# A change to a kernel

A Trainium2 kernel in Tile. Each change is traced through the code before it is run; then its result is given, and at the end why.

## The inputs

From the reference program:

~~~python
D_MODEL = 1024
BATCH = 1
SEQ = 256
DEPTH = 2
CHUNK = 64
Q_BLOCK = 128
HEAD_DIM = 64
N_BRANCHES = 4
BRANCH_WIDTH = 4 * HEAD_DIM
DIFF_HEADS = 4
DIFF_DH = HEAD_DIM // 2
CHUNK_HEADS = 4
BAND_PREV = 8
REL_CLIP = 128
MLA_HEADS = 4
MLA_Q_LORA = D_MODEL // 4
MLA_KV_LORA = D_MODEL // 8
MLA_NOPE = HEAD_DIM
MLA_ROPE = HEAD_DIM // 2
MLA_V = HEAD_DIM
ROPE_BASE = 10000.0
FOX_HEADS = 4
T5_BUCKETS = 32
T5_MAX_DIST = 128
N_GROUPS = 4
EXPERTS_PER_GROUP = 8
N_EXPERTS = N_GROUPS * EXPERTS_PER_GROUP
TOP_K = 2
D_EXPERT = D_MODEL // 2
MOE_BLOCK = 256
DEEPNORM_ALPHA = (2 * DEPTH) ** 0.25
DEEPNORM_BETA = (8 * DEPTH) ** -0.25
NORM_EPS = 1e-5
NEG_INF = -1e30
IN_SPLITS = (
    DIFF_HEADS * HEAD_DIM, DIFF_HEADS * HEAD_DIM, DIFF_HEADS * HEAD_DIM,
    CHUNK_HEADS * HEAD_DIM, CHUNK_HEADS * HEAD_DIM, CHUNK_HEADS * HEAD_DIM,
    MLA_Q_LORA, MLA_KV_LORA, MLA_ROPE,
    FOX_HEADS * HEAD_DIM, FOX_HEADS * HEAD_DIM, FOX_HEADS * HEAD_DIM, FOX_HEADS,
)
~~~

The reference program's inputs, by name, type and shape:

~~~text
x: float32 [1, 256, 1024]
ln_in_g: float32 [1024]
ln_in_b: float32 [1024]
t5_table: float32 [32, 4]
w_in: float32 [2, 1024, 2724]
b_forget: float32 [2, 4]
diff_lambda: float32 [2, 4, 32]
diff_norm_g: float32 [2, 64]
chunk_rel_bias: float32 [2, 257, 4]
mla_q_norm_g: float32 [2, 256]
mla_kv_norm_g: float32 [2, 128]
mla_w_uq: float32 [2, 256, 384]
mla_w_ukv: float32 [2, 128, 512]
w_gate: float32 [2, 4, 1024, 1024]
b_gate: float32 [2, 4, 1024]
w_branch: float32 [2, 4, 256, 1024]
w_out: float32 [2, 1024, 1024]
ln1_g: float32 [2, 1024]
ln1_b: float32 [2, 1024]
router_group_w: float32 [2, 1024, 4]
router_group_b: float32 [2, 4]
router_expert_w: float32 [2, 1024, 32]
router_expert_b: float32 [2, 32]
expert_w1: float32 [2, 32, 1024, 512]
expert_w3: float32 [2, 32, 1024, 512]
expert_w2: float32 [2, 32, 512, 1024]
ln2_g: float32 [2, 1024]
ln2_b: float32 [2, 1024]
~~~

## The kernel

This version passes the check below. Parts that the changes do not touch are left out, as marked.

~~~python
import math
import numpy as np
import concourse.bass as bass
import concourse.tile as tile
from concourse import mybir
from concourse.bass import ds
F32 = mybir.dt.float32
I32 = mybir.dt.int32
AF = mybir.ActivationFunctionType
OP = mybir.AluOpType
AX = mybir.AxisListType
L, S, D = 2, 256, 1024
DIN = 2724
NE, FE = 32, 512
C = 64
ALPHA = (2 * L) ** 0.25
EPS = 1e-5
NEG = -1e30
F32R = mybir.dt.float32r
RING, LATE, LATER = 4, 3, 3
STAGE, GT = 2, 2
ORDER = (2, 3, 0, 1)
T5_BUCKETS, T5_MAX = 32, 128
def t5_bucket(rel):
    nb = T5_BUCKETS // 2
    max_exact = nb // 2
    n = np.abs(rel)
    nf = np.maximum(n, 1).astype(np.float32)
    large = max_exact + (np.log(nf / np.float32(max_exact)) / np.float32(math.log(T5_MAX / max_exact))
                         * np.float32(nb - max_exact)).astype(np.int32)
    return np.where(rel > 0, nb, 0) + np.where(n < max_exact, n, np.minimum(large, nb - 1))
_C = {}
# ... lines 33 to 52 left out
def pack(parts):
    off = 0
    for k, a in parts.items():
        _C[k] = (off, a.shape[1])
        off += a.shape[1]
    return np.concatenate(list(parts.values()), 1)
def rsqrt(nc, pool, v, n):
    b = pool.tile([128, n], I32, name="rs_b")
    y = pool.tile([128, n], F32, name="rs_y")
    a = pool.tile([128, n], F32, name="rs_a")
    vh = pool.tile([128, n], F32, name="rs_v")
# ... lines 64 to 66 left out
    for _ in range(3):
        if n == 1:
            nc.vector.scalar_tensor_tensor(a, y, y, vh, op0=OP.mult, op1=OP.mult)
        else:
            nc.vector.tensor_tensor(a, y, y, op=OP.mult)
            nc.vector.tensor_tensor(a, a, vh, op=OP.mult)
        nc.vector.scalar_tensor_tensor(y, a, 1.5, y, op0=OP.add, op1=OP.mult)
    return y
class Ring:
    def __init__(self, jobs):
        self.jobs, self.tiles, self.home, self.slots, self.next = jobs, {}, {}, [], 0
    def add(self, pool, n, late=None):
        self.slots += [(pool, late)] * n
        self.fill()
    def remove(self, pool):
        self.slots = [s for s in self.slots if s[0] is not pool]
    def fill(self):
        while self.next < len(self.jobs):
            key, job = self.jobs[self.next]
            slot = next((s for s in self.slots if s[1] is None or key[:2] in [(s[1], w) for w in ("w1", "w3", "w2")]), None)
            if slot is None:
                return
            self.slots.remove(slot)
            self.home[key] = slot
            self.tiles[key] = slot[0].tile([128, 4096], F32, name="wslot")
            job(self.tiles[key])
            self.next += 1
    def __getitem__(self, key):
        return self.tiles[key]
    def free(self, *keys):
        for key in keys:
            del self.tiles[key]
            self.slots.append(self.home.pop(key))
        self.fill()
def program(tc, I, out):
# ... lines 102 to 104 left out
    PS = bass.MemoryType.PSUM
    const = ctx.enter_context(tc.tile_pool(name="const", bufs=1))
    ringp = ctx.enter_context(tc.tile_pool(name="ring", bufs=RING))
    small = ctx.enter_context(tc.tile_pool(name="small", bufs=2))
    def pool_(**kw):
        return tc.tile_pool(reuse_waits="tile", **kw)
    def bcast(src, n):
        return bass.AP(tensor=src.tensor, offset=src.offset, ap=[[0, 128], [1, n]])
    def load_gb(i, pool, tags, queue=nc.gpsimd, **kw):
        gb = []
        for j, tag in enumerate(tags):
            t = pool.tile([128, 2 * D // len(tags)], F32, name="gb", tag=tag, **kw)
            n = t.shape[1]
            queue.dma_start(t, bcast(I["lnrows"][i, n * j:n * j + n], n))
            gb += [t[:, c:c + 512] for c in range(0, n, 512)]
        return gb[:2], gb[2:]
    h = const.tile([128, 2, D], F32, name="h")
    nc.sync.dma_start(h[:, 0], I["x"][0:128])
    nc.scalar.dma_start(h[:, 1], I["x"][128:256])
    cp = const.tile([128, I["params"].shape[1]], F32, name="cp")
    first = sum(_C["ln0"])
    nc.gpsimd.dma_start(cp[:, :first], I["params"][:, :first])
    nc.scalar.dma_start(cp[:, first:], I["params"][:, first:])
    def K(name):
        o, n = _C[name]
        return cp[:, o:o + n]
    ident, uinc, ustr = K("ident"), K("uinc"), K("ustr")
    ones = const.tile([128, 128], F32, name="ones")
# ... lines 133 to 135 left out
    def cols(src, *ranges):
        def job(t):
            n = sum(b - a for a, b in ranges)
            tv = t[:, :8 * n].rearrange("p (k f) -> p k f", k=8)
            sv = src.rearrange("(p k) f -> p k f", k=8)
            o = 0
            for a, b in ranges:
                nc.sync.dma_start(tv[:, :, o:o + b - a], sv[:, :, a:b])
                o += b - a
        return job
    def rows_kp(src, a, b):
        def job(t):
            n = b - a
            nc.sync.dma_start(t[:, :8 * n].rearrange("p (k f) -> p k f", k=8),
                              src[:, a:b].rearrange("(k p) f -> p k f", p=128))
        return job
    def branches(l, n0, n1):
        def job(t):
            tv = t.rearrange("p (n k f) -> p n k f", n=2, k=2)
            for i, n in enumerate((n0, n1)):
                nc.sync.dma_start(tv[:, i], w_br[l, n].rearrange("(k p) f -> p k f", p=128))
        return job
    def flat(src, k):
        def job(t):
            nc.sync.dma_start(t, src.rearrange("(p k) f -> p (k f)", k=k))
        return job
    def pair_halves(ka, a, kb, b, axis):
        held = []
        def half(t, src, i):
            k = src.shape[0] // 128
            n = 4096 // k // 2
            s = (slice(None), slice(None), slice(n * i, n * i + n)) if axis else (slice(None), slice(k // 2 * i, k // 2 * i + k // 2))
            nc.sync.dma_start(t.rearrange("p (k f) -> p k f", k=k)[s], src.rearrange("(p k) f -> p k f", k=k)[s])
        def first(t):
            held.append(t)
            half(t, a, 0)
        def second(t):
            half(t, b, 0)
            half(held[0], a, 1)
            half(t, b, 1)
        return [(ka, first), (kb, second)]
    jobs = []
    for l in range(L):
        wi = w_in[l]
        def gates(n):
            return [((l, "g", n, a), cols(w_gate[l, n], (512 * a, 512 * a + 512))) for a in range(2)]
# ... lines 182 to 187 left out
        for i in range(NE // 2 + 1):
            if i < NE // 2:
                jobs += [((l, "w1", 2 * i), flat(w1[l, 2 * i], 8)), ((l, "w3", 2 * i), flat(w3[l, 2 * i], 8))]
            if i:
                e = 2 * i - 2
                if i < NE // 2:
                    jobs += [((l, "w2", e), flat(w2[l, e], 4)), ((l, "w2", e + 1), flat(w2[l, e + 1], 4))]
                else:
                    jobs += pair_halves((l, "w2", e), w2[l, e], (l, "w2", e + 1), w2[l, e + 1], 1)
            if i < NE // 2:
                e = 2 * i + 1
                if e < NE - 1:
                    jobs += [((l, "w1", e), flat(w1[l, e], 8)), ((l, "w3", e), flat(w3[l, e], 8))]
                else:
                    jobs += pair_halves((l, "w1", e), w1[l, e], (l, "w3", e), w3[l, e], 0)
    ring = Ring(jobs)
    ring.add(ringp, 1)
    def norm(t, src, st, act=False):
        mv = small.tile([128, 2], F32, name="ln_mv")
        nc.vector.bn_aggr(mv, st)
        v = small.tile([128, 1], F32, name="ln_v")
        nc.vector.tensor_scalar(v, mv[:, 1:2], EPS, None, op0=OP.add)
        y = rsqrt(nc, small, v, 1)
        nm = small.tile([128, 1], F32, name="ln_nm")
        nc.vector.scalar_tensor_tensor(nm, mv[:, 0:1], -1.0, y, op0=OP.mult, op1=OP.mult)
        nc.scalar.activation(h[:, t, 0:512], src[0], AF.Identity, bias=nm, scale=y)
        if act:
            nc.scalar.activation(h[:, t, 512:1024], src[1], AF.Identity, bias=nm, scale=y)
        else:
            nc.vector.tensor_scalar(h[:, t, 512:1024], src[1], mv[:, 0:1], y, op0=OP.subtract, op1=OP.mult)
    def halves(t):
        return [h[:, t, 512 * a:512 * a + 512] for a in range(2)]
    def affine(t, g, b, *engines):
        for a in range(2):
            s = slice(512 * a, 512 * a + 512)
            e = engines[a % len(engines)]
            e.tensor_tensor(h[:, t, s], h[:, t, s], g[a], op=OP.mult)
            e.tensor_tensor(h[:, t, s], h[:, t, s], b[a], op=OP.add)
    def turn(psum, k0, ts):
        hv = h.rearrange("t a (p k) -> t a k p", k=8)
        n = 4 // len(ts)
        ps = psum.tile([128, n, 128 * len(ts)], F32, name="tp")
        for i, t in enumerate(ts):
            for k in range(n):
                nc.tensor.transpose(ps[:, k, 128 * i:128 * i + 128], hv[:, t, k0 + k], ident)
        return ps
    def residual_ffn(acc, t):
        for a in range(2):
            nc.tensor.matmul(acc[t][a], K("alpha"), halves(t)[a], start=True, stop=False, skip_group_check=True)
    late_stack = [contextlib.ExitStack() for _ in range(L)]
    moe_small = ctx.enter_context(tc.tile_pool(name="moe_small", bufs=1))
    for t in range(2):
        st = small.tile([128, 2, 6], F32, name="ln_st")
        for a in range(2):
            nc.vector.bn_stats(st[:, a], halves(t)[a])
        norm(t, halves(t), st)
    def derive(l, dv):
        lam_init = 0.8 - 0.6 * math.exp(-0.3 * l)
        hbg = const.tile([128, 32], F32, name=f"hbg{l}")
        nc.vector.tensor_scalar(hbg, K(f"cols{l}")[:, 0:32], 0.5, None, op0=OP.mult)
        lp = small.tile([128, 2, 32], F32, name="lp")
        lr = dv[:, l, 0:128].rearrange("p (a b d) -> p a b d", a=2, b=2)
        nc.vector.tensor_tensor(lp, lr[:, :, 0], lr[:, :, 1], op=OP.mult)
        ls = small.tile([128, 2], F32, name="ls")
        nc.vector.tensor_reduce(ls, lp, axis=AX.X, op=OP.add)
        nc.scalar.activation(ls, ls, AF.Exp)
        nlam = const.tile([128, 1], F32, name=f"nlam{l}")
        nc.vector.scalar_tensor_tensor(nlam, ls[:, 1:2], -lam_init, ls[:, 0:1], op0=OP.add, op1=OP.subtract)
        dg = const.tile([128, 64], F32, name=f"dg{l}")
# ... lines 257 to 259 left out
    def mixing(l):
# ... lines 261 to 266 left out
        p1 = c3.enter_context(pool_(name=f"att{l}", bufs=1, side="right"))
        p2 = c3.enter_context(pool_(name=f"attb{l}", bufs=2, side="right"))
        c4 = c2.enter_context(contextlib.ExitStack())
        mm = c4.enter_context(pool_(name=f"mm{l}", bufs=3, space=PS))
# ... lines 271 to 275 left out
        uq = p1.tile([128, 2, 384], F32, name="uq")
        nc.sync.dma_start(uq, I["mla_w_uq"][l].rearrange("(k p) f -> p k f", p=128))
        ukv = p1.tile([128, 512], F32, name="ukv")
# ... lines 279 to 281 left out
        def rel_bias(g, queue):
            B = p1.tile([128, 4, 256], F32, name="rB")
            queue.dma_start(B, bass.AP(tensor=g.tensor, offset=g.offset, ap=[[1, 128], [384, 4], [1, 256]]))
            nc.gpsimd.memset(B[0:64, :, 0:64], NEG)
            return B
        tB = rel_bias(I["t5g"], nc.sync)
        if l == 0:
            dv = p1.tile([128, L, 192], F32, name="dv")
            nc.scalar.dma_start(dv, I["derive"])
        hThi = h8.tile([128, 8, 256], F32R, name="hThi", tag="h8")
        hTlo = h8.tile([128, 8, 256], F32R, name="hTlo", tag="h8")
        def w8(n, *key):
            return ring[(l, *key)][:, :8 * n].rearrange("p (k f) -> p k f", k=8)
        def split(w):
            w, room, engine = w if isinstance(w, tuple) else (w, None, nc.vector)
            a, b = w.shape[1:]
            big = a * b > 512
            hi, lo = [room[:, i].rearrange("p (a b) -> p a b", a=a) for i in range(2)] if room is not None else [stage.tile([128, 1024 if big else 512], F32R, name=name + "12"[big], bufs=STAGE if big else 1)
                      [:, :a * b].rearrange("p (a b) -> p a b", a=a) for name in ("hi", "lo")]
            nc.scalar.activation(hi, w, AF.Copy)
            engine.tensor_tensor(lo, w, hi.bitcast(F32), op=OP.subtract)
            return hi, lo
        class Stream:
            def __init__(self, *gens):
                def chain():
                    for g in gens:
                        yield from g
                self.gen = chain()
                self.parts = split(next(self.gen))
            def step(self, n=1):
                for _ in range(n):
                    if self.parts is not None:
                        try:
                            w = self.gen.send(self.parts)
                        except StopIteration:
                            self.parts = None
                            return
                        self.parts = split(w)
            def drain(self):
                while self.parts is not None:
                    self.step()
        def three(ps, st, mv, start, stop):
            nc.tensor.matmul(ps, st[0], mv[0], start=start, stop=False)
            nc.tensor.matmul(ps, st[0], mv[1], start=False, stop=False)
            nc.tensor.matmul(ps, st[1], mv[0], start=False, stop=stop)
        def lin_T(W, c0):
            ps = mm.tile([128, 2, 256], F32, name="mm")
            for j in range(2):
                hi, lo = yield W[:, :, c0 + 128 * j:c0 + 128 * j + 128]
                for k in range(8):
                    three(ps[:, j], (hi[:, k], lo[:, k]), (hThi[:, k], hTlo[:, k]), k == 0, k == 7)
            return ps
        def lin_N(W, n, engine=nc.vector):
            out = [mm.tile([128, 512], F32, name="mm") for _ in range(2)]
            for k0 in range(0, 8, 2):
                hi, lo = yield W[:, k0:k0 + 2, :n], None, nc.vector if k0 > 2 else engine
                for t in range(2):
                    ts = slice(128 * t, 128 * t + 128)
                    for k in range(2):
                        three(out[t][:, :n], (hThi[:, k0 + k, ts], hTlo[:, k0 + k, ts]), (hi[:, k], lo[:, k]),
                              k0 + k == 0, k0 + k == 7)
            return out
        def qk_T(W, scale, out):
            qk = p1.tile([128, 2, 2, 256], F32, name="qk", bufs=4)
            ps = yield from lin_T(W, 0)
            nc.scalar.activation(qk[:, 0], ps, AF.Copy, scale=scale)
            ps = yield from lin_T(W, 256)
            nc.vector.tensor_copy(qk[:, 1], ps)
            out += [qk[:, 0], qk[:, 1]]
        oTs = {}
        def attention(n, qk, bias, v, diff=False):
            if diff:
                halves = [((f, f + 2), [[(0, 2 * f), (2, 2 * f + 4)], [(1, 2 * f + 1), (3, 2 * f + 5)]]) for f in (0, 1)]
            else:
                halves = [((0, 1, 2, 3), [[(0, 0), (2, 2)], [(1, 1), (3, 3)]])]
            po = None
            kb = ((0, 0), (1, 0), (1, 1))
            for heads, banks in halves:
                P = p1.tile([128, 4, 384], F32, name="P", tag="s6", bufs=3)
                mx = small.tile([128, 2, 4], F32, name="mx")
                sm = small.tile([128, 2, 4], F32, name="sm")
                rs = small.tile([128, 2, 4], F32, name="rs")
                for t in range(2):
                    nk = 128 * (t + 1)
                    tiles = [lgp.tile([128, 2, nk], F32, name="lg") for _ in banks]
# ... lines 367 to 379 left out
                if diff:
                    c1 = small.tile([128, 2, 2], F32, name="c1")
                    nc.vector.tensor_scalar(c1, rs[:, :, 1:4:2], nlam, None, op0=OP.mult)
                    for hh in range(2):
                        for t in range(2):
                            sl = slice(0, 128) if t == 0 else slice(128, 384)
                            nc.vector.tensor_scalar(P[:, 2 * hh + 1, sl], P[:, 2 * hh + 1, sl], c1[:, t, hh:hh + 1],
                                                    None, op0=OP.mult)
# ... lines 388 to 391 left out
                if po is None:
                    po = op_.tile([128, 2, 4, 64], F32, name="po")
                nh = len(heads)
                for b, (t, kt) in enumerate(kb):
                    ps = tp.tile([128, 4, 128], F32, name="tp")
                    for hh in range(nh):
                        nc.tensor.transpose(ps[:, hh], P[:, 2 * hh if diff else hh, 128 * b:128 * b + 128], ident)
                    PT = p2.tile([128, 4, 128], F32, name="PT")
                    if b == 1:
                        nc.scalar.activation(PT[:, :nh], ps[:, :nh], AF.Copy)
                    else:
                        nc.vector.tensor_copy(PT[:, :nh], ps[:, :nh])
                    yield
# ... lines 405 to 407 left out
            o = p1.tile([128, 2, 4, 64], F32, name="o")
            if not diff:
                nc.vector.tensor_tensor(o, po, rs[:, :, :, None].to_broadcast([128, 2, 4, 64]), op=OP.mult)
            else:
                nc.scalar.activation(o, po, AF.Copy)
                sq = p1.tile([128, 2, 4, 64], F32, name="sq")
                nc.vector.tensor_tensor(sq, o, o, op=OP.mult)
                ss = small.tile([128, 8], F32, name="dss")
                nc.vector.tensor_reduce(ss, sq.rearrange("p a b d -> p (a b) d"), axis=AX.X, op=OP.add)
                v8 = small.tile([128, 8], F32, name="v8")
# ... lines 418 to 422 left out
            ps = tp.tile([128, 2, 2, 128], F32, name="tp")
# ... lines 424 to 427 left out
            hi = op0.tile([128, 2, 256], F32R, name="oThi")
            lo = op0.tile([128, 2, 256], F32R, name="oTlo")
# ... lines 430 to 434 left out
        def m_lin():
            mla["ps"] = yield from lin_N(w8(416, "m"), 416, nc.gpsimd if l else nc.vector)
        def m_norm():
            cab = p1.tile([128, 1600], F32, name="cab", tag="s6", bufs=3)
            ca = cab[:, 0:832].rearrange("p (t d) -> p t d", t=2)
            cqT = cab[:, 832:1600].rearrange("p (b t) -> p b t", b=3)
            ss = small.tile([128, 2, 2], F32, name="mss")
            junk = p1.tile([128, 256], F32, name="junk", tag="o")
# ... lines 443 to 449 left out
            v4 = small.tile([128, 4], F32, name="mv4")
# ... lines 451 to 457 left out
            for t in range(2):
                ps = tp.tile([128, 4, 128], F32, name="tp")
# ... lines 460 to 466 left out
        def f_lin():
            yield from qk_T(w8(512, "fqk"), 64 ** -0.5, fqk)
            ring.free((l, "fqk"))
            W = w8(260, "fv")
            fv = p1.tile([128, 2, 4, 64], F32, name="v", bufs=4)
            fx = small.tile([128, 2, 4], F32, name="fx")
            for t, ps in enumerate((yield from lin_N(W, 260))):
                nc.scalar.activation(fv[:, t].rearrange("p a d -> p (a d)"), ps[:, :256], AF.Copy)
                nc.vector.tensor_tensor(fx[:, t], ps[:, 256:260], rows[:, 0:4], op=OP.add)
            ring.free((l, "fv"))
            fox.update(v=fv, x=fx)
        def m_qkv():
            qkn = p1.tile([128, 2, 2, 4, 96], F32, name="qkn", tag="s6", bufs=3)
            q_n, k_n = qkn[:, 0], qkn[:, 1]
            mvv = p1.tile([128, 2, 4, 64], F32, name="v", bufs=4)
            rab = p1.tile([128, 2, 2, 4, 2, 16], F32, name="rab", tag="sq")
# ... lines 483 to 486 left out
            def rope(dst, src, t, nh, a, b):
                X = src.rearrange("p g (s d) -> p g s d", s=2)
                Y = dst.rearrange("p g (s d) -> p g s d", s=2)
                nc.vector.tensor_tensor(a, X, cs[:, t, None, None, :].to_broadcast([128, nh, 2, 16]), op=OP.mult)
                nc.vector.tensor_tensor(b, X, sn[:, t, None, None, :].to_broadcast([128, nh, 2, 16]), op=OP.mult)
                nc.vector.tensor_tensor(Y[:, :, 0], a[:, :, 0], b[:, :, 1], op=OP.subtract)
                nc.vector.tensor_tensor(Y[:, :, 1], b[:, :, 0], a[:, :, 1], op=OP.add)
            mqT = p1.tile([96, 4, 256], F32, name="mqT", tag="qk", bufs=4)
            mkT = p1.tile([96, 4, 256], F32, name="mkT", tag="qk", bufs=4)
            for t in range(2):
                ts = slice(128 * t, 128 * t + 128)
                ps = lgp.tile([128, 512], F32, name="lg")
# ... lines 499 to 502 left out
                ps = lgp.tile([128, 512], F32, name="lg")
# ... lines 504 to 507 left out
                kr = small.tile([128, 1, 32], F32, name="kr")
                a1 = small.tile([128, 1, 2, 16], F32, name="kra")
                b1 = small.tile([128, 1, 2, 16], F32, name="krb")
# ... lines 511 to 513 left out
            for t in range(2):
                ts = slice(128 * t, 128 * t + 128)
                for src, dst in ((q_n, mqT), (k_n, mkT)):
                    ps = tp.tile([128, 4, 128], F32, name="tp")
# ... lines 518 to 521 left out
            mB = p1.tile([128, 256], F32, name="mB")
# ... lines 523 to 528 left out
        def f_att():
            fx, fv = fox["x"], fox["v"]
            nl = small.tile([128, 8], F32, name="nl")
            na = small.tile([128, 8], F32, name="na")
# ... lines 533 to 539 left out
            nlb = p1.tile([128, 8, 128], F32, name="nlb", tag="s6", bufs=3)
            nc.vector.tensor_copy(nlb, nl[:, :, None].to_broadcast([128, 8, 128]))
            yield
            pcum = op_.tile([128, 2, 4], F32, name="po")
# ... lines 544 to 546 left out
            cum = small.tile([128, 2, 4], F32, name="cum")
            nc.vector.tensor_copy(cum, pcum)
            fB = p1.tile([128, 4, 384], F32, name="fB", tag="s6", bufs=3)
            for hh in range(4):
                ps = lgp.tile([128, 2, 128], F32, name="lg")
# ... lines 552 to 559 left out
                if hh % 2:
                    yield
            yield from attention(3, qk64(*fqk), lambda m, t: fB[:, m, 0:128] if t == 0 else fB[:, m, 128:384], fv)
        def qk64(q, k):
            def f(m, t, nk):
                b = 64 * (m % 2)
                return q[b:b + 64, m // 2, 128 * t:128 * t + 128], k[b:b + 64, m // 2, :nk]
            return f
        dqk, cqk, dcv = [], [], []
        def d_lin():
            yield from qk_T(w8(512, "dqk"), 32 ** -0.5, dqk)
            ring.free((l, "dqk"))
        def dc_lin():
            W = w8(512, "dcv")
            dcv.extend(p1.tile([128, 2, 4, 64], F32, name="v", bufs=4) for _ in range(2))
            for t, ps in enumerate((yield from lin_N(W, 512))):
                nc.scalar.activation(dcv[0][:, t].rearrange("p a d -> p (a d)"), ps[:, :256], AF.Copy)
                nc.vector.tensor_copy(dcv[1][:, t].rearrange("p a d -> p (a d)"), ps[:, 256:])
            ring.free((l, "dcv"))
            yield from qk_T(w8(512, "cqk"), 64 ** -0.5, cqk)
            ring.free((l, "cqk"))
        def qk32(m, t, nk):
            b = 32 * (m % 4)
            return dqk[0][b:b + 32, m // 4, 128 * t:128 * t + 128], dqk[1][b:b + 32, m // 4, :nk]
        def unit():
            return p0.tile([128, 2, 256], F32, name="mg", bufs=4)
        mg, parts = [], []
        def gate(n):
            i = ORDER.index(n)
            br = ring[(l, "br", i // 2)].rearrange("p (n k f) -> p n k f", n=2, k=2)
            for a in range(2):
                W = w8(512, "g", n, a)
                for j2 in range(2):
                    pg = yield from lin_T(W, 256 * j2)
                    gt = p0.tile([128, 2, 256], F32, name="gt", bufs=GT)
# ... lines 595 to 599 left out
                    pb = lgp.tile([128, 2, 256], F32, name="lg")
# ... lines 601 to 611 left out
                    else:
                        nc.vector.tensor_tensor(gt, mg[u], gt, op=OP.add)
                        if u < 3:
                            both = mgs.tile([128, 2, 2, 256], F32R, name="mgs", bufs=3)
                            mhi, mlo = both[:, 0], both[:, 1]
                        else:
                            mhi, mlo = [p0.tile([128, 2, 256], F32R, name="mgp", tag="mg", bufs=4) for _ in range(2)]
# ... lines 619 to 624 left out
        def weave(stream, steps, n=1):
            for _ in steps:
                stream.step(n)
        s = Stream(m_lin(), f_lin(), d_lin())
        ln = K(f"ln{2 * l}")
        for k0 in range(0, 8, 2):
            ps = turn(tp, k0, (0, 1))
            full = p2.tile([128, 2, 256], F32, name="full", tag="PT")
            for k in range(2):
                g, b = ln[:, k0 + k:k0 + k + 1], ln[:, 8 + k0 + k:9 + k0 + k]
                nc.scalar.activation(hThi[:, k0 + k], ps[:, k], AF.Identity, bias=b, scale=g)
                if k0 % 4:
                    nc.scalar.activation(full[:, k], ps[:, k], AF.Identity, bias=b, scale=g)
                else:
                    nc.vector.tensor_scalar(full[:, k], ps[:, k], g, b, op0=OP.mult, op1=OP.add)
            nc.vector.tensor_tensor(hTlo[:, k0:k0 + 2], full, hThi[:, k0:k0 + 2].bitcast(F32), op=OP.subtract)
        while "ps" not in mla:
            s.step()
        weave(s, m_norm())
        if l == 0:
            with tc.issue_after(mla["last"].ins):
                derived.extend(derive(i, dv) for i in range(L))
        hbg, nlam, dg = derived[l]
        weave(s, m_qkv())
        s.drain()
        s = Stream(dc_lin())
        weave(s, f_att())
        s.drain()
        s = Stream(gate(2))
        weave(s, attention(0, qk32, lambda m, t: tB[:, m // 2, back[t]], dcv[0], diff=True))
        s.drain()
        cB = rel_bias(I["crb"][l], nc.gpsimd)
        s = Stream(gate(3))
        weave(s, attention(1, qk64(*cqk), lambda m, t: cB[:, m, back[t]], dcv[1]))
        s.drain()
        c3.close()
        latep = late_stack[l].enter_context(pool_(name=f"late{l}", bufs=LATE, side="right"))
        mgs = c2.enter_context(pool_(name=f"mgs{l}", bufs=1, side="right"))
        ring.add(latep, LATE, l)
        gb = load_gb(2 * l, mgs, ("mgs", "mgs"), bufs=3)
        for t in range(2):
            affine(t, *gb, nc.gpsimd)
        sts = [small.tile([128, 2, 6], F32, name="ln_st") for _ in range(2)]
        def residual(t, a, ps):
            hs = h[:, t, 512 * a:512 * a + 512]
            nc.vector.scalar_tensor_tensor(hs, hs, ALPHA, ps, op0=OP.mult, op1=OP.add)
            nc.vector.bn_stats(sts[t][:, a], hs)
        def w_out_lin():
            gb1 = load_gb(1 + 2 * l, op0, ("oThi", "oTlo", "oThi", "oTlo"))
            rooms = [h8.tile([128, 2, D], F32R, name="room", tag="h8") for _ in range(2)]
            def part(ps, t, u, hi, lo):
                ts = slice(128 * t, 128 * t + 128)
                for k in range(2):
                    three(ps[t], [x[:, k, ts] for x in parts[u]], (hi[:, k], lo[:, k]), u + k == 0, u + k == 4)
            W = w8(512, "o", 0)
            ps = [mm.tile([128, 512], F32, name="mm") for _ in range(2)]
            for u in range(4):
                hi, lo = yield W[:, 2 * u:2 * u + 2]
                for t in range(2):
                    part(ps, t, u, hi, lo)
            for t in range(2):
                residual(t, 0, ps[t])
            W = w8(512, "o", 1)
            ps = [lgp.tile([128, 512], F32, name="lg") for _ in range(2)]
            wu = []
            for u in range(4):
                wu.append((yield W[:, 2 * u:2 * u + 2] if u < 2 else (W[:, 2 * u:2 * u + 2], rooms[u - 2], nc.vector)))
                part(ps, 0, u, *wu[-1])
            ring.free((l, "o", 0), (l, "o", 1))
            for t in range(2):
                if t:
                    for u in range(4):
                        part(ps, 1, u, *wu[u])
                residual(t, 1, ps[t])
                norm(t, halves(t), sts[t], t == 0)
            return gb1
        def tail():
            fin.append((yield from w_out_lin()))
        ln = K(f"ln{2 * l + 1}")
        rb = K(f"rb{l}")[0:40]
        ps = op_.tile([40, 1], F32, name="po")
        for k in range(8):
            nc.tensor.matmul(ps, rw[:, k], ln[:, 8 + k:9 + k], start=k == 0, stop=k == 7)
        nc.vector.tensor_tensor(rb, rb, ps, op=OP.add)
        nc.vector.tensor_tensor(rw, rw, ln[:, 0:8, None].to_broadcast([128, 8, 40]), op=OP.mult)
        fin = []
        Stream(gate(0), gate(1), tail()).drain()
        lg = moe_small.tile([128, 2, 40], F32, name="rlg")
        c4.close()
        moe = contextlib.ExitStack()
        accp = moe.enter_context(pool_(name=f"acc{l}", bufs=1, space=PS))
        acc = [[accp.tile([128, 512], F32, name=f"acc{t}{a}") for a in range(2)] for t in range(2)]
        order = c2.enter_context(contextlib.ExitStack())
        order.enter_context(tc.manual_schedule(engines={mybir.EngineType.PE}))
        for t in range(2):
            zT = h8.tile([128, 8, 128], F32, name="zT", tag="h8")
            pr = op_.tile([40, 128], F32, name="po")
            for k0, ps in [(k0, turn(tp, k0, (t,))) for k0 in (0, 4)]:
                if t and k0:
                    nc.vector.tensor_copy(zT[:, k0:k0 + 4], ps)
                else:
                    nc.scalar.activation(zT[:, k0:k0 + 4], ps, AF.Copy)
                for k in range(k0, k0 + 4):
                    nc.tensor.matmul(pr, rw[:, k], zT[:, k], start=k == 0, stop=k == 7)
            affine(t, *fin[0], nc.gpsimd)
            lT = h8.tile([40, 128], F32, name="lT", tag="h8")
            nc.scalar.activation(lT, pr, AF.Identity, bias=rb)
            ps = tp.tile([128, 40], F32, name="tp")
            nc.tensor.transpose(ps, lT, ident[0:40, 0:40])
            nc.vector.tensor_copy(lg[:, t], ps)
        residual_ffn(acc, 0)
        c2.close()
        laterp = late_stack[l].enter_context(pool_(name=f"later{l}", bufs=LATER, side="right"))
        ring.add(laterp, LATER, l)
        return lg, (latep, laterp), moe, acc
    def routing(lg, pool, psp):
        V = nc.vector
        U32 = mybir.dt.uint32
        pair = pool.tile([128, 2, 2, 32], F32, name="pair")
        OH = pool.tile([128, 2, 32], F32, name="OH")
        vals = []
        for t in range(2):
            gv = pool.tile([128, 8], F32, name=f"gv{t}")
            gi = pool.tile([128, 8], U32, name=f"gi{t}")
            V.max(gv, lg[:, t, 0:8])
            V.max_index(gi, gv, lg[:, t, 0:8])
            el = pool.tile([128, 32], F32, name=f"el{t}")
            V.tensor_tensor(el, K("group"), gi[:, 0:1].to_broadcast([128, 32]), op=OP.not_equal)
            V.scalar_tensor_tensor(el, el, NEG, lg[:, t, 8:40], op0=OP.mult, op1=OP.add)
            ev = pool.tile([128, 8], F32, name=f"ev{t}")
            ei = pool.tile([128, 8], U32, name=f"ei{t}")
            V.max(ev, el)
            V.max_index(ei, ev, el)
            V.tensor_tensor(pair[:, t], K("iota32")[:, None, :].to_broadcast([128, 2, 32]),
                            ei[:, 0:2, None].to_broadcast([128, 2, 32]), op=OP.is_equal)
            V.tensor_tensor(OH[:, t], pair[:, t, 0], pair[:, t, 1], op=OP.add)
            vals.append((gv, el, ev))
        pp = psp.tile([128, 2, 32], F32, name="px")
        nc.tensor.matmul(pp[:, 0], ustr, OH[:, 0], start=True, stop=True)
        nc.tensor.matmul(pp[:, 1], ones, OH[:, 0], start=True, stop=False)
        nc.tensor.matmul(pp[:, 1], ustr, OH[:, 1], start=False, stop=True)
        pos = pool.tile([128, 2, 32], F32, name="pos")
        V.scalar_tensor_tensor(pos, pp, 1.0, OH, op0=OP.add, op1=OP.mult)
        return pos, OH, pair, vals
    def gates_of(lg, pair, vals, pool):
        V = nc.vector
        G = pool.tile([128, 2, 32], F32, name="G")
        for t, (gv, el, ev) in enumerate(vals):
            neg = pool.tile([128, 2], F32, name="neg")
            V.tensor_scalar(neg[:, 0:1], gv[:, 0:1], -1.0, None, op0=OP.mult)
            V.tensor_scalar(neg[:, 1:2], ev[:, 0:1], -1.0, None, op0=OP.mult)
            ex = pool.tile([128, 32], F32, name="ex")
            sm = pool.tile([128, 2], F32, name="gsm")
            nc.scalar.activation(ex[:, 0:4], lg[:, t, 0:4], AF.Exp, bias=neg[:, 0:1], accum_out=sm[:, 0:1])
            nc.scalar.activation(ex, el, AF.Exp, bias=neg[:, 1:2], accum_out=sm[:, 1:2])
            e2 = pool.tile([128, 2], F32, name="e2")
            nc.scalar.activation(e2, ev[:, 0:2], AF.Exp, bias=neg[:, 1:2])
            V.reciprocal(sm, sm)
            V.tensor_scalar(e2, e2, sm[:, 1:2], None, op0=OP.mult)
            den = pool.tile([128, 1], F32, name="den")
            V.tensor_tensor(den, e2[:, 0:1], e2[:, 1:2], op=OP.add)
            V.reciprocal(den, den)
            V.tensor_scalar(e2, e2, sm[:, 0:1], den, op0=OP.mult, op1=OP.mult)
            V.tensor_scalar(G[:, t], pair[:, t, 0], e2[:, 0:1], None, op0=OP.mult)
            V.scalar_tensor_tensor(G[:, t], pair[:, t, 1], e2[:, 1:2], G[:, t], op0=OP.mult, op1=OP.add)
        return G
    def overflow_list(OH, pool, psp):
        V = nc.vector
        nb = S // C - 1
        T = psp.tile([128, 2, 32], F32, name="T")
        for t in range(2):
            nc.tensor.matmul(T[:32, 0, 0:1], OH[:, t], ones[:, 0:1], start=t == 0, stop=t == 1)
        act = pool.tile([32, nb], F32, name="act")
        cnt = pool.tile([32, 2], F32, name="cnt")
        yield
        V.tensor_copy(cnt[:, 0:1], T[:32, 0, 0:1])
        V.tensor_scalar(act, K("over")[0:32], cnt[:, 0:1], None, op0=OP.is_lt)
        sel = pool.tile([32, 3, nb, 8], F32, name="sel")
        lin = pool.tile([32, 24], F32, name="lin")
        V.tensor_reduce(cnt[:, 1:2], act, axis=AX.X, op=OP.add)
        nc.tensor.matmul(T[:32, 1, 0:1], ustr[0:32, 0:32], cnt[:, 1:2], start=True, stop=True)
        yield
        rk = pool.tile([32, nb], F32, name="rk")
        V.tensor_scalar(rk, K("iota1")[0:32, 0:nb], T[:32, 1, 0:1], None, op0=OP.add)
        V.tensor_tensor(sel[:, 0], K("iota1")[0:32, None, 0:8].to_broadcast([32, nb, 8]),
                        rk[:, :, None].to_broadcast([32, nb, 8]), op=OP.is_equal)
        V.tensor_tensor(sel[:, 2], sel[:, 0], act[:, :, None].to_broadcast([32, nb, 8]), op=OP.mult)
        V.tensor_scalar(sel[:, 0], sel[:, 2], K("iota32c")[0:32], None, op0=OP.mult)
        V.tensor_tensor(sel[:, 1], sel[:, 2], K("over")[0:32, :, None].to_broadcast([32, nb, 8]), op=OP.mult)
        V.tensor_reduce(lin[:, 0:16].rearrange("p (a i) -> p a i", a=2), sel[:, 0:2].rearrange("p a b i -> p a i b"),
                        axis=AX.X, op=OP.add)
        V.tensor_copy(lin[:, 16:17], cnt[:, 1:2])
        pl = psp.tile([128, 32], F32, name="T")
        nc.tensor.matmul(pl[:, 0:17], ones[0:32], lin[:, 0:17], start=True, stop=True)
        lst = pool.tile([128, 17], I32, name="lst")
        V.tensor_copy(lst, pl[:, 0:17])
        before = pool.tile([128, 8], F32, name="before")
        V.tensor_copy(before, pl[:, 8:16])
        yield lst, before
    def experts(l, lg, late, c2, acc):
        p1 = c2.enter_context(pool_(name=f"moe{l}", bufs=1))
        p2 = c2.enter_context(pool_(name=f"moeb{l}", bufs=2))
        wkp = c2.enter_context(pool_(name=f"wk{l}", bufs=1, space=PS, side="right"))
        p1.tile([128, D], F32, name="ys")
        hk = h.rearrange("t a (p k) -> t a k p", k=8)
        def start_up():
            nonlocal pos, OH, G
            pos, OH, pair, vals = routing(lg, p1, wkp)
            st[0] = dict(Dm=placed(0))
            first = overflow_list(OH, p1, wkp)
            next(first)
            residual_ffn(acc, 1)
            next(first)
            gathers = gather(0)
            next(gathers)
            first = next(first)
            next(gathers)
            G = gates_of(lg, pair, vals, p1)
            hidden(0, 0, first)
        pos = OH = G = None
        def act_pair(hps, psT, gT, fill=(None, None)):
            hs = p1.tile([128, 4, 128], F32, name="hs")
            nc.scalar.activation(hs, hps.rearrange("q (p j) -> q j p", j=4), AF.Copy)
            if fill[0]:
                fill[0]()
            ps = psT.tile([128, 4, 128], F32, name="T")
            for j in range(4):
                nc.tensor.transpose(ps[:, j], hs[:, j], ident)
            if fill[1]:
                fill[1]()
            th = p1.tile([128, 4, C], F32, name="th")
            nc.scalar.activation(th, ps[:, :, 0:C], AF.Tanh, scale=0.5)
            nc.vector.scalar_tensor_tensor(th, th, 1.0, ps[:, :, 0:C], op0=OP.add, op1=OP.mult)
            nc.vector.scalar_tensor_tensor(gT, th, 0.5, ps[:, :, C:2 * C], op0=OP.mult, op1=OP.mult)
        def overflow(lst, before):
            n_over = nc.values_load(lst[0:1, 16:17], min_val=0, max_val=8)
            with tc.For_i(0, n_over, 1) as i:
                ev = nc.values_load(lst[0:1, ds(i, 1)], engines=[mybir.EngineType.SP, mybir.EngineType.DVE],
                                    min_val=0, max_val=NE - 1)
                pe = p1.tile([128, 2], F32, name="ope")
                ge = p1.tile([128, 2], F32, name="oge")
                nc.vector.tensor_scalar(pe, pos[:, :, ds(ev, 1)].rearrange("p a b -> p (a b)"), before[:, ds(i, 1)], None,
                                        op0=OP.subtract)
                nc.vector.tensor_copy(ge, G[:, :, ds(ev, 1)].rearrange("p a b -> p (a b)"))
                Dm = p2.tile([128, 2, C], F32, name="Dm")
                Dg = p1.tile([128, 2, C], F32, name="Dg")
                for t in range(2):
                    nc.vector.tensor_scalar(Dm[:, t], io, pe[:, t:t + 1], None, op0=OP.is_equal)
                    nc.vector.tensor_scalar(Dg[:, t], Dm[:, t], ge[:, t:t + 1], None, op0=OP.mult)
                px = wkp.tile([128, 8, C], F32, name="px")
                for k in range(8):
                    for t in range(2):
                        nc.tensor.matmul(px[:, k], hk[:, t, k], Dm[:, t], start=t == 0, stop=t == 1)
                xg = p2.tile([128, 8, C], F32, name="xg")
                nc.vector.tensor_copy(xg, px)
                ph = wkp.tile([128, FE], F32, name="py")
                for k in range(8):
                    wt = p1.tile([128, 2, FE], F32, name="ys")
                    for s, src in enumerate((w1, w3)):
                        nc.sync.dma_start(wt[:, s], src[l, ds(ev, 1)].rearrange("o (p k) f -> (o p) k f", k=8)[:, k])
                    for s in range(2):
                        nc.tensor.matmul(ph[C * s:C * s + C], xg[:, k], wt[:, s], start=k == 0, stop=k == 7)
                gT = p2.tile([128, 4, C], F32, name="gT0")
                act_pair(ph, wkp, gT)
                pd = wkp.tile([C, 2, 128], F32, name="T")
                for t in range(2):
                    nc.tensor.transpose(pd[:, t], Dg[:, t], ident)
                DgT = p2.tile([C, 2, 128], F32, name="DgT")
                nc.vector.tensor_copy(DgT, pd)
                py = [wkp.tile([C, 512], F32, name=nm) for nm in ("py", "px")]
                for j in range(4):
                    wt = p1.tile([128, D], F32, name="ys")
                    nc.sync.dma_start(wt, w2[l, ds(ev, 1)].rearrange("o (p k) f -> (o p) k f", k=4)[:, j])
                    for a in range(2):
                        nc.tensor.matmul(py[a], gT[:, j], wt[:, 512 * a:512 * a + 512], start=j == 0, stop=j == 3)
                ys = p1.tile([C, D], F32, name="ys")
                for a in range(2):
                    nc.vector.tensor_copy(ys[:, 512 * a:512 * a + 512], py[a])
                for t in range(2):
                    for a in range(2):
                        nc.tensor.matmul(acc[t][a], DgT[:, t], ys[:, 512 * a:512 * a + 512], start=False, stop=False,
                                         skip_group_check=True)
        st = {}
        io = K("iota1")
        def placed(i):
            Dm = p2.tile([128, 2, 2, C], F32, name="Dm")
            pv = pos[:, :, 2 * i:2 * i + 2, None].to_broadcast([128, 2, 2, C])
            nc.vector.tensor_tensor(Dm, io[:, None, None, :].to_broadcast([128, 2, 2, C]), pv, op=OP.is_equal)
            return Dm
        def gather(i):
            Dm = st[i]["Dm"]
            xg = st[i]["xg"] = p2.tile([128, 8, 2 * C], F32, name="xg")
            for k0 in (0, 4):
                px = wkp.tile([128, 4, 2 * C], F32, name="py" if i == 0 and k0 else "px")
                for k in range(4):
                    for t in range(2):
                        nc.tensor.matmul(px[:, k], hk[:, t, k0 + k], Dm[:, t].rearrange("p e s -> p (e s)"),
                                         start=t == 0, stop=t == 1)
                nc.vector.tensor_copy(xg[:, k0:k0 + 4], px)
                yield
        def scatter(i):
            Dg = p1.tile([128, 2, 2, C], F32, name="Dg")
            gv = G[:, :, 2 * i:2 * i + 2, None].to_broadcast([128, 2, 2, C])
            nc.vector.tensor_tensor(Dg, st[i]["Dm"], gv, op=OP.mult)
            pd = wkp.tile([128, 2, 128], F32, name="T")
            for t in range(2):
                nc.tensor.transpose(pd[:, t], Dg[:, t].rearrange("p e s -> p (e s)"), ident)
            DgT = p2.tile([128, 2, 128], F32, name="DgT")
            nc.vector.tensor_copy(DgT, pd)
            st[i]["DgT"] = DgT
        def hidden(i, e, first=None, fill=(None, None)):
            xg = st[i]["xg"]
            ph = wkp.tile([128, FE], F32, name="ph")
            W = [ring[(l, w, 2 * i + e)].rearrange("p (k f) -> p k f", k=8) for w in ("w1", "w3")]
            for k in range(8):
                for s in range(2):
                    nc.tensor.matmul(ph[C * s:C * s + C], xg[:, k, C * e:C * e + C], W[s][:, k],
                                     start=k == 0, stop=k == 7)
            if first:
                overflow(*first)
            ring.free((l, "w1", 2 * i + e), (l, "w3", 2 * i + e))
            gT = p2.tile([128, 4, C], F32, name=f"gT{e}")
            act_pair(ph, wkp, gT, fill)
            st[i]["gT", e] = gT
        def y_part(i, a):
            if a == 0:
                st[i]["ys"] = p1.tile([128, D], F32, name="ys")
            W = [ring[(l, "w2", 2 * i + e)].rearrange("p (j d) -> p j d", j=4) for e in range(2)]
            py = wkp.tile([128, 512], F32, name="px" if a else "py")
            for j in range(4):
                for e in range(2):
                    nc.tensor.matmul(py[C * e:C * e + C], st[i]["gT", e][:, j],
                                     W[e][:, j, 512 * a:512 * a + 512], start=j == 0, stop=j == 3)
            nc.scalar.activation(st[i]["ys"][:, 512 * a:512 * a + 512], py, AF.Copy)
            if a:
                ring.free((l, "w2", 2 * i), (l, "w2", 2 * i + 1))
        def combine(i, *parts):
            for t, a in parts:
                nc.tensor.matmul(acc[t][a], st[i]["DgT"][:, t], st[i]["ys"][:, 512 * a:512 * a + 512],
                                 start=False, stop=i == n - 1, skip_group_check=True)
                if i == n - 1:
                    nc.vector.bn_stats(sts[t][:, a], acc[t][a])
        every = [(t, a) for t in range(2) for a in range(2)]
        sts = [small.tile([128, 2, 6], F32, name="ln_st") for _ in range(2)]
        n = NE // 2
        with tc.manual_schedule(engines={mybir.EngineType.PE}):
            start_up()
        for i in range(n):
            if i:
                hidden(i, 0)
                for a in range(2):
                    y_part(i - 1, a)
            else:
                scatter(i)
            if i == n - 1:
                break
            hidden(i, 1)
            st[i + 1] = dict(Dm=placed(i + 1))
            for _ in gather(i + 1):
                pass
            scatter(i + 1)
            if i:
                combine(i - 1, *every)
        with tc.manual_schedule(engines={mybir.EngineType.PE}):
            hidden(n - 1, 1, fill=(lambda: combine(n - 2, every[0]), lambda: combine(n - 2, *every[1:3])))
            y_part(n - 1, 0)
            combine(n - 2, every[3])
            y_part(n - 1, 1)
            combine(n - 1, *every)
        for pool in late:
            ring.remove(pool)
        late_stack[l].close()
        if l == L - 1:
            gb = load_gb(2 + 2 * l, p2, ("xg", "xg"), queue=nc.sync)
        for t in range(2):
            norm(t, acc[t], sts[t])
        if l == L - 1:
            for t in range(2):
                affine(t, *gb, nc.vector, nc.gpsimd)
                for a in range(2):
                    s = slice(512 * a, 512 * a + 512)
                    (nc.scalar if a else nc.sync).dma_start(out[128 * t:128 * t + 128, s], h[:, t, s])
        c2.close()
    for l in range(L):
        experts(l, *mixing(l))
    ctx.close()
def layout(inputs):
    A = {k: np.asarray(v) for k, v in inputs.items()}
    r = 127 - np.arange(384)
    d = {"x": A["x"].reshape(S, D)}
    ln = [(A["ln_in_g"], A["ln_in_b"])]
    for l in range(L):
        ln += [(A["ln1_g"][l], A["ln1_b"][l]), (A["ln2_g"][l], A["ln2_b"][l])]
    d["lnrows"] = np.stack([np.concatenate(p) for p in ln])
    d["t5g"] = A["t5_table"][t5_bucket(r)].T
    d["crb"] = A["chunk_rel_bias"][:, np.clip(r, -128, 128) + 128].transpose(0, 2, 1)
    parts = consts()
    parts = {"ident": parts["ident"], "ln0": np.concatenate([v.reshape(128, 8) for v in ln[0]], 1), **parts}
    for l in range(L):
        rb = [A["router_group_b"][l], np.full(4, NEG, np.float32), A["router_expert_b"][l], np.zeros(88, np.float32)]
        parts[f"rb{l}"] = np.concatenate(rb)[:, None]
        parts[f"rows{l}"] = np.broadcast_to(A["b_forget"][l], (128, 4))
        parts[f"cols{l}"] = np.concatenate([A["b_gate"][l].reshape(32, 128).T, A["mla_q_norm_g"][l].reshape(2, 128).T,
                                            A["mla_kv_norm_g"][l][:, None]], 1)
        rw = np.concatenate([A["router_group_w"][l], np.zeros((D, 4), np.float32), A["router_expert_w"][l]], 1)
        parts[f"rw{l}"] = rw.reshape(128, 8 * 40)
    for i, p in enumerate(ln[1:], 1):
        parts[f"ln{i}"] = np.concatenate([v.reshape(128, 8) for v in p], 1)
    d["params"] = pack(parts)
    d["derive"] = np.broadcast_to(np.concatenate([A["diff_lambda"].reshape(L, 128), A["diff_norm_g"]], 1)[None], (128, L, 192))
    for n in ("w_in", "mla_w_uq", "mla_w_ukv", "w_gate", "w_branch", "w_out", "expert_w1", "expert_w3", "expert_w2"):
        d[n] = A[n]
    return {k: np.ascontiguousarray(v) for k, v in d.items()}
def kernel(**inputs):
    import concourse.bacc as bacc
    from concourse.bass_utils import run_bass_kernel_spmd
    arrays = {f"in_{k}_dram": v for k, v in layout(inputs).items()}
    nc = bacc.Bacc("TRN2", target_bir_lowering=False, num_devices=1)
    I = {k[3:-5]: nc.dram_tensor(k, v.shape, mybir.dt.from_np(v.dtype), kind="ExternalInput").ap()
         for k, v in arrays.items()}
    out = nc.dram_tensor("out_0_dram", (S, D), F32, kind="ExternalOutput").ap()
    with tile.TileContext(nc) as tc:
        program(tc, I, out)
    r = run_bass_kernel_spmd(nc, [arrays], core_ids=[0])
    return r.results[0]["out_0_dram"].reshape(1, S, D)
~~~

## The check

Each version is built for the chip and then run in the instruction-level simulator with its race detector on. The run must end, and the outputs must be finite and agree with the reference within bounds. A version can fail by a data race, a semaphore race, a deadlock, NaN or inf, wrong values, a read of memory that it has not written, or a refusal by the build. The simulator fills memory that was never written with NaN and refuses most reads of bytes that still belong to an earlier tile. Tile gives a tile its slot at its first write; tiles of one tag take their slots in the order in which the code first writes them, while other ready work may be reordered; a deadlock over slots is found when the kernel is built.

## Change 1, to the kernel above

~~~diff
--- before.py
+++ after.py
@@ -840,7 +840,8 @@
             first = next(first)
             next(gathers)
             G = gates_of(lg, pair, vals, p1)
-            hidden(0, 0, first)
+            hidden(0, 0)
+            st['first'] = first
         pos = OH = G = None
         def act_pair(hps, psT, gT, fill=(None, None)):
             hs = p1.tile([128, 4, 128], F32, name="hs")
@@ -884,12 +885,12 @@
                         nc.sync.dma_start(wt[:, s], src[l, ds(ev, 1)].rearrange("o (p k) f -> (o p) k f", k=8)[:, k])
                     for s in range(2):
                         nc.tensor.matmul(ph[C * s:C * s + C], xg[:, k], wt[:, s], start=k == 0, stop=k == 7)
-                gT = p2.tile([128, 4, C], F32, name="gT0")
+                gT = p1.tile([128, 4, C], F32, name="ogT")
                 act_pair(ph, wkp, gT)
                 pd = wkp.tile([C, 2, 128], F32, name="T")
                 for t in range(2):
                     nc.tensor.transpose(pd[:, t], Dg[:, t], ident)
-                DgT = p2.tile([C, 2, 128], F32, name="DgT")
+                DgT = p1.tile([C, 2, 128], F32, name="oDgT")
                 nc.vector.tensor_copy(DgT, pd)
                 py = [wkp.tile([C, 512], F32, name=nm) for nm in ("py", "px")]
                 for j in range(4):
@@ -971,7 +972,7 @@
             start_up()
         for i in range(n):
             if i:
-                hidden(i, 0)
+                hidden(i, 0, st['first'] if i == 4 else None)
                 for a in range(2):
                     y_part(i - 1, a)
             else:
~~~

### Trace

1. The hunks.
- `start_up`: `hidden(0, 0, first)` becomes `hidden(0, 0)`, and `st['first'] = first` keeps the pair (`lst`, `before`).
- `overflow`: `gT` moves from `p2` tag `gT0` (2 slots) to `p1` tag `ogT` (1 slot, 4·64·4 = 1024 bytes). `DgT` moves from `p2` tag `DgT` to `p1` tag `oDgT` (2·128·4 = 1024 bytes).
- Main loop: `hidden(i, 0, st['first'] if i == 4 else None)`, so the dynamic loop now runs at pair 4, outside the PE `manual_schedule` block.

2. Does the stored value exist, and is it the right object? `first = next(first)` receives `yield lst, before`, and `overflow(*first)` unpacks two tiles. `st = {}` is executed before `start_up()` is called. Other keys of `st` are integers, and nothing iterates over `st`. With n = 16, i = 4 occurs once per layer, so overflow is neither dropped nor doubled.

3. Do `lst`, `before`, `pos`, `G` survive until pair 4? All are `p1` tiles with one slot. `lst` and `before` are created only in `overflow_list`, `pos` only in `routing`, `G` only in `gates_of`, each called once per layer. `h`, read through `hk`, is written next by `norm` after the last combine. The registers from `values_load` are created inside `overflow`, so they move with it.

4. Live tiles at the loop, i = 4. End of i = 3 ran `hidden(3,1)`, `placed(4)`, `gather(4)`, `scatter(4)`, `combine(2)`. Still needed: xg(4), gT0(3), gT1(3), DgT(3), DgT(4), and `ph` of expert 8.
- `DgT`: both `p2` slots are live, since `combine(3)` comes at the end of i = 4. A loop tile under that tag would have waited on later code. `oDgT` avoids it.
- `gT0`: gT0(3) is read by `y_part(3, a)` after the loop, and gT0(4) is written after it. `ogT` leaves that two-slot rotation undisturbed.
- `xg`: xg(3) was last read by `hidden(3,1)`, so one slot is available. Afterwards xg(5) follows `hidden(4,1)`, the last reader of xg(4).
- `Dm`: Dm(4) was last read in `scatter(4)`, so neither slot is held by a future reader.

5. Could single-slot `ys` deadlock? ys(2) was last read by `combine(2)`, before the loop. ys(3) is created in `y_part(3,0)`, after `hidden(4,0)`. The streamed weights and the loop's `ys` fit between them. `Dg`, `hs` and `th` have likewise finished their earlier uses: Dg(4) ends in the transposes of `scatter(4)`.

6. PSUM, one slot per tag. `ph` stays held across the loop, but the loop takes slots only of `px`, `py`, `T`. The loop's own order, `py` as hidden accumulator, `T`, `T`, then new `py` and `px`, has every earlier reader in front.

7. Is the accumulation still right? Both rows of `acc` began through `residual_ffn` with `start=True`. `combine(0)` to `combine(2)` and the overflow matmuls use `start=False`. The Trainium skill's PSUM page says a matmul without `first_mm` adds where its bit is set, so the new order changes only fp32 rounding.

8. Does leaving `manual_schedule` lose an order? The needed edges are data dependencies through `acc`, `ph`, `xg` and weights, which Tile tracks. Expert 8's weights are freed only after `overflow`. Ring jobs already issued wait on slots whose last readers precede the loop, so the SP queue does not wait on code behind it.

9. New operands: `ogT` has 128 partitions and is written by VectorE in `act_pair`, then read as a stationary operand. `oDgT` has 64 partitions, is written by `tensor_copy(DgT, pd)`, then read with `ys` on the same 64. Both writes precede the reads in every trip.

10. Space, bytes per partition. Ten weight slots: 163,840. `h`: 8,192. `ones`: 512. Visible `small` tags twice: about 2,700. Derived tiles and `rlg`: about 1,150. `p1` before: about 10,900. `p2`: 16,384. Parameters visible by name come to about 6,000. This is near 209,700, plus 2,048 gives about 211,700 against the skill's roughly 208 KiB (212,992). `consts` and lines 133 to 135 are left out, so the sum stays incomplete; the printed lines do not exceed the limit.

11. Weighing. No printed line yields a race, stale read or slot cycle. The riskiest access is the loop's `DgT` while DgT(3) and DgT(4) are live, closed by `name="oDgT"`. The remaining doubt is the tight SBUF total, which would be a build refusal. A pass is the forecast.

Verdict before the run: it passes the check (chance of passing: 73 in 100).

### Result

The version passed the check.

## Why change 1 passed

A near version deadlocked:

~~~text
DeadlockException: Deadlock detected!
Tile DgT_3748 (needed by I-3640, BassTileLoopBlock from kernel.py::862) is waiting for a slot of tag 'DgT' (without tag= or offset=, a tile's tag is its name) of pool 'moeb0' (bufs=2); all of that tag's slots are held by DgT_3478, DgT_3603.
Tile ph_3816 (needed by I-3817, InstMatmult from kernel.py::942) is waiting for a slot of tag 'ph' (without tag= or offset=, a tile's tag is its name) of pool 'wk0' (bufs=1); all of that tag's slots are held by ph_3609.
[cut]
~~~

From that version to this one:

~~~diff
--- before.py
+++ after.py
@@ -886,10 +886,10 @@
                     for s in range(2):
                         nc.tensor.matmul(ph[C * s:C * s + C], xg[:, k], wt[:, s], start=k == 0, stop=k == 7)
-                gT = p2.tile([128, 4, C], F32, name="gT0")
+                gT = p1.tile([128, 4, C], F32, name="ogT")
                 act_pair(ph, wkp, gT)
                 pd = wkp.tile([C, 2, 128], F32, name="T")
                 for t in range(2):
                     nc.tensor.transpose(pd[:, t], Dg[:, t], ident)
-                DgT = p2.tile([C, 2, 128], F32, name="DgT")
+                DgT = p1.tile([C, 2, 128], F32, name="oDgT")
                 nc.vector.tensor_copy(DgT, pd)
                 py = [wkp.tile([C, 512], F32, name=nm) for nm in ("py", "px")]
~~~

The likeliest break is the loop's `DgT` at pair 4. The end of i = 3 ran `scatter(4)` and then `combine(2)`, so DgT(3) and DgT(4) fill both slots of `p2` tag `DgT`. DgT(3) is released only by `combine(3)`, at the end of i = 4. That needs ys(3), whose single `p1` slot comes after the loop's own `ys` tiles.

The near version still wrote `DgT = p2.tile([C, 2, 128], F32, name="DgT")`. Its message shows the loop block waiting for `DgT_3748` while `DgT_3478` and `DgT_3603` hold all slots: likely DgT(3) and DgT(4). The wait of `ph_3816` on `ph_3609` likely follows, since the reader of expert 8's `ph` comes after the loop.

`DgT = p1.tile([C, 2, 128], F32, name="oDgT")` removes the cycle. The deciding rule, from Tile's slot order and the message, is that a tile cannot wait for a slot whose release must itself wait for that tile's own work. A release that only stands later in the code is allowed: the `DgT` of `scatter(i + 1)` takes the slot that `combine(i - 1)`, written after it, gives up.

In the unchanged kernel, `hidden(0, 0, first)` ran before `scatter(0)`, so no pair's `DgT` existed. The `ogT` line appears unneeded for this cycle: gT0(2) was already read by `y_part(2, a)`, leaving a slot. That version alone was not run.

The trace in hindsight. The forecast was right. Step 4 decided it: it named DgT(3) and DgT(4) as live and predicted the wait that the near version shows. Step 5 supplies the other half, the single `ys` slot.



Step 10 rested in part on left-out lines: `consts` and lines 133 to 135. Its ten weight slots are the printed `bufs` of the three pools, RING + LATE + LATER = 4 + 3 + 3. The added 2,048 bytes recount as 2 · 1,024. The pass settles that the build finds room and that the outputs stay within bounds on the inputs that were run; nothing printed shows whether the dynamic loop took a trip there. A simulator pass settles nothing about the chip.

To carry over. When a loop that allocates from shared tags is moved later in a software pipeline, count the tiles of each tag still live there and check that the loop can get a slot without a release that must itself wait for the loop; here a separate tag, `oDgT`, removed the one full tag.
